# A change to a kernel

A Trainium2 kernel in Tile. Each change is traced through the code before it is run; then its result is given, and at the end why.

## The inputs

From the reference program:

~~~python
D_MODEL = 1024
BATCH = 1
SEQ = 1024
DEPTH = 1
DEC_BATCH = 8
DEC_SEQ = 4
PAST_LEN = 4096
PAGE_SIZE = 128
N_HEADS_A = 8
N_KV_A = 2
HD_A = 64
GROUP_A = N_HEADS_A // N_KV_A
WINDOW = 128
BLOCK = WINDOW
ROPE_THETA = 500000.0
ROPE_DIM = HD_A // 4
N_HEADS_R = 4
DK_R = 128
DV_R = 256
RET_CHUNK = 128
RET_THETA = 10000.0
D_FF = 3 * D_MODEL
CONV_W = 3
EPS = 1e-6
NEG_INF = -1e30
Q_A = N_HEADS_A * HD_A
KV_A = N_KV_A * HD_A
QK_R = N_HEADS_R * DK_R
V_R = N_HEADS_R * DV_R
D_IN = Q_A + 2 * KV_A + 2 * QK_R + 2 * V_R + 2 * D_MODEL
kernel_name = 'hybrid_swa_sink_retention_convffn_step'
_drawn_inputs = setup_inputs
def setup_inputs(seed: int = 0) -> dict:
    key = jax.random.key(seed)
    ks = jax.random.split(key, 20)
    F2 = 2 * D_FF
    def nrm(k, shape, scale):
        return jax.random.normal(k, shape, jnp.float32) * scale
    return {
        'x_prompt': nrm(ks[0], (BATCH, SEQ, D_MODEL), 1.0),
        'x_sample': nrm(ks[1], (DEC_BATCH, DEC_SEQ, D_MODEL), 1.0),
        'cache_k': nrm(ks[2], (DEPTH, DEC_BATCH, WINDOW, N_KV_A, HD_A), 1.0),
        'cache_v': nrm(ks[3], (DEPTH, DEC_BATCH, WINDOW, N_KV_A, HD_A), 1.0),
        'state_ret': nrm(ks[4], (DEPTH, DEC_BATCH, N_HEADS_R, DK_R, DV_R), 0.3),
        'state_conv': nrm(ks[5], (DEPTH, DEC_BATCH, CONV_W - 1, F2), 1.0),
        'w_in': nrm(ks[6], (DEPTH, D_MODEL, D_IN), D_MODEL ** -0.5),
        'attn_sinks': nrm(ks[7], (DEPTH, N_HEADS_A), 0.5),
        'w_a_proj': nrm(ks[8], (DEPTH, Q_A, D_MODEL), Q_A ** -0.5),
        'w_r_proj': nrm(ks[9], (DEPTH, V_R, D_MODEL), V_R ** -0.5),
        'w_o': nrm(ks[10], (DEPTH, D_MODEL, D_MODEL), D_MODEL ** -0.5),
        'g_pre_mix': 1.0 + nrm(ks[11], (DEPTH, D_MODEL), 0.05),
        'g_post_mix': 1.0 + nrm(ks[12], (DEPTH, D_MODEL), 0.05),
        'g_pre_ffn': 1.0 + nrm(ks[13], (DEPTH, D_MODEL), 0.05),
        'g_post_ffn': 1.0 + nrm(ks[14], (DEPTH, D_MODEL), 0.05),
        'w_up': nrm(ks[15], (DEPTH, D_MODEL, F2), D_MODEL ** -0.5),
        'conv_w': nrm(ks[16], (DEPTH, CONV_W, F2), CONV_W ** -0.5),
        'conv_b': nrm(ks[17], (DEPTH, F2), 0.01),
        'w_down': nrm(ks[18], (DEPTH, D_FF, D_MODEL), D_FF ** -0.5),
    }
def setup_inputs(seed=0):
    import zlib
    import numpy as np
    out = dict(_drawn_inputs(seed))
    spreads = {}
    factors = {'attn_sinks': 22.64, 'conv_b': 6.899}
    for name, (base, spread) in spreads.items():
        noise = np.random.default_rng([zlib.crc32(name.encode()), seed]).standard_normal(out[name].shape)
        drawn = base * np.exp(spread * noise) if base else spread * noise
        out[name] = __import__('jax').numpy.asarray(drawn.astype(out[name].dtype))
    for name, factor in factors.items():
        out[name] = (out[name] * factor).astype(out[name].dtype)
    return out
~~~

## The kernel

This version passes the check below. Parts that the changes do not touch are left out, as marked.

~~~python
import itertools
import numpy as np
from contextlib import ExitStack
import concourse.bass as bass
import concourse.tile as tile
from concourse import mybir
from concourse.masks import make_identity
F32 = mybir.dt.float32
F32R = mybir.dt.float32r
U32 = mybir.dt.uint32
AF = mybir.ActivationFunctionType
ALU = mybir.AluOpType
AX = mybir.AxisListType
PSUM = bass.MemoryType.PSUM
DRAM = bass.MemoryType.DRAM
P = 128
D = 1024
KD = D // P
SEQ = 1024
NB = 8
DB, DS = 8, 4
NS = DB * DS
T = NS + SEQ
SMP = 8
CHUNKS = [(0, 288), (288, 384), (672, 384)]
CTILES = [(8, 0, 1), (2, 3, 4), (5, 6, 7)]
LCHUNKS = [(0, 416), (416, 384), (800, 256)]
LTILES = [(8, 0, 1, 2), (3, 4, 5), (6, 7)]
PAST = 4096
DFF = 3072
F2 = 2 * DFF
NPAIR = DFF // P
SLICE = 4
EPS = 1e-6
NEG = -1e30
Q0, K0, V0, QR0, KR0, VR0, GR0, GA0, GM0 = (
    0, 512, 640, 768, 1280, 1792, 2816, 3840, 4864)
GAMMA = [1.0 - 2.0 ** (-5 - h) for h in range(4)]
DK_SCALE = 128.0 ** -0.5
def rows(tt):
    return NS if tt == SMP else P
def cols(tt):
    return slice(0, NS) if tt == SMP else slice(NS + P * tt, NS + P * tt + P)
def constants():
    f = np.float32
    pos = np.concatenate([np.tile(PAST + np.arange(DS), DB), np.arange(SEQ)]).astype(f)
# ... lines 47 to 55 left out
    rcos, rsin = np.cos(th).astype(f), np.sin(th).astype(f)
# ... lines 57 to 88 left out
A_SHUF = [i + 8 if i < 8 else (i - 8 if i < 16 else i) for i in range(32)]
R_SHUF = [i ^ 1 for i in range(32)]
NPRE = 3
N_T = 16
NGR = 3
NG1 = 3
NLAST = 2
A11, A12, A22, S1, S2, S3, S4 = range(7)
PORD = (A11, A12, S2, S3, A22, S1, S4)
HW = T // 4
ROWS_A22 = [(0, NS), (NS, P), (NS + P, HW - NS - P), (2 * HW + 8, P), (2 * HW + 8 + P, P)]
ROWS_S4 = [(HW, P), (HW + P, P), (2 * HW - 8, 16)]
LASTP = [(0, 136, [(3 * HW, 8), (3 * HW + 8, P)]), (136, 128, [(3 * HW + 136, P)])]
NU = 6 * DB
UW = NU + 2 + SEQ
def trunk(ctx, tc, I, O):
    nc = tc.nc
    mult, add, sub = ALU.mult, ALU.add, ALU.subtract
    V, S, G, TE = nc.vector, nc.scalar, nc.gpsimd, nc.tensor
    ld, st = nc.sync, nc.gpsimd
    def pool(name, bufs=1, stack=None, side="right", **kw):
        if stack is not None:
            kw.update(side=side, reuse_waits="tile")
        return (stack or ctx).enter_context(tc.tile_pool(name=name, bufs=bufs, **kw))
    w_in, w_up, w_down = I["w_in"][0], I["w_up"][0], I["w_down"][0]
# ... lines 114 to 116 left out
    gm_d = dram.tile([2 * KD, P, T], F32, name="gm_d")
    a_d = dram.tile([KD, P, T], F32, name="a_d")
    z_d = dram.tile([4, P, 7, 2, HW], F32, name="z_d")
    r_d = dram.tile([4, 1, P, KD, 2 * P], F32, name="r_d")
    new_d = dram.tile([2, NS, P], F32, name="new_d")
    x2_d = dram.tile([NB + 1, P, D], F32, name="x2_d")
    h_d = dram.tile([NPAIR, P, T], F32, name="h_d")
    t_d = dram.tile([NPAIR // 2, P, 4, 2, HW], F32, name="t_d")
    s_d = dram.tile([4, 3, P, KD, 2 * P], F32, name="s_d")
    cst = pool("cst")
    sml = pool("sml", 4)
    wraw = pool("wraw", 2)
    wsp = pool("wsp", 3)
    x_stack, t_stack, ps_stack, tr_stack, at_stack = (ExitStack() for _ in range(5))
    xpool = pool("xpool", stack=x_stack, side="left")
    tpool = pool("tpool", N_T, stack=t_stack, side="left")
    def ppool(name, bufs, stack):
        return pool(name, bufs, stack=stack, side="left", space=PSUM)
    pmm = ppool("pmm", 2, ps_stack)
    pa = ppool("pa", 3, ps_stack)
    pb = ppool("pb", 2, ps_stack)
    pc1 = ppool("pc1", 1, ps_stack)
    def TT(name, shape=(P, T), dt=F32):
        return tpool.tile(list(shape), dt, name=name, tag="T")
    gt_stack, rt_stack, ph_stack = ExitStack(), ExitStack(), ExitStack()
    gpool = pool("gpool", 2, stack=gt_stack)
    rpool = pool("rpool", 3, stack=rt_stack)
    def RT(name):
        return rpool.tile([P, 384], F32, name=name, tag="rope")
    def GT(name):
        return gpool.tile([P, 384], F32, name=name, tag="stage")
    def pin(ins):
        tc.keep_in_program_order(ins)
    PIN = [False]
    def pinned(ins):
        if PIN[0]:
            pin(ins)
    def psum(pl, tag, dt=F32):
        return pl.tile([P, 512], dt, name="ps_" + tag, tag=tag)
    def ps_mm():
        return psum(pmm, "mm")
    def ps_a(dt=F32):
        return psum(pa, "a", dt)
    def ps_b(dt=F32):
        return psum(pb, "b", dt)
    def ps_c(dt=F32):
        return psum(pc1, "c", dt)
    def ps_8(j=0):
        return psum(p8, "mt"[j])
    def ps_t():
        return ps_8(1)
    ident = cst.tile([P, P], F32, name="ident")
    make_identity(nc, ident)
    mhalf = cst.tile([P, 16], F32, name="mhalf")
    G.memset(mhalf, -0.5)
    X = (xpool.tile([P, KD, T], F32R, name="xh"), xpool.tile([P, KD, T], F32R, name="xl"))
    def f32(ap):
        return ap.bitcast(F32)
    def ew(eng, out, in0, in1, op):
        if eng is V:
            pinned(V.scalar_tensor_tensor(out=out, in0=in0, scalar=1.0, in1=in1, op0=mult, op1=op))
        else:
            eng.tensor_tensor(out=out, in0=in0, in1=in1, op=op)
    def split(hi, lo, src, eng=None):
        pinned(S.copy(out=hi, in_=src))
        ew(eng or V, lo, src, f32(hi), sub)
    def weights(k, n, parts, where=None, eng=None, later=None):
        raw = wraw.tile([P, k, n], F32, name="w_raw", tag="raw")
        for dst, src in parts:
            ld.dma_start(out=dst(raw), in_=src)
        if where is not None:
            tag = {"tag": "T"} if where is tpool else {"bufs": 2}
            hi = where.tile([P, k, n], F32R, name="w_hiT", **tag)
            lo = where.tile([P, k, n], F32R, name="w_loT", **tag)
        else:
            hi = wsp.tile([P, k, n], F32R, name="w_hi", tag="hi")
            lo = wsp.tile([P, k, n], F32R, name="w_lo", tag="lo")
# ... lines 194 to 199 left out
        return hi, lo
    def wcols(w, c0, n, r0=0, k=KD, **kw):
        src = w[r0:r0 + k * P, c0:c0 + n].rearrange("(k p) n -> p k n", p=P)
        return weights(k, n, [(lambda r: r, src)], **kw)
    def mm3(ps, wh, wl, xh, xl, start, stop, **kw):
        TE.matmul(ps, wh, xh, start=start, stop=False, **kw)
        TE.matmul(ps, wh, xl, start=False, stop=False, **kw)
        TE.matmul(ps, wl, xh, start=False, stop=stop, **kw)
    def sample_cols(t):
        for i in range(2):
            G.tensor_copy(out=t[:, :, NS * i:NS * i + NS], in_=X[i][:, :, 0:NS])
    def halves_of(t):
        return t.rearrange("p (j x c) -> p j x c", j=2, x=2)
    def actX(k, c0, n):
        return X[0][:, k, c0:c0 + n], X[1][:, k, c0:c0 + n]
    def gemm_chunk(w, act, c0, n, nk=KD, n0=0, ps=None):
        wh, wl = w
        ps = ps_mm() if ps is None else ps
        for k in range(nk):
            xh, xl = act(k, c0, n)
            mm3(ps[:, :n], wh[:, k, n0:n0 + P], wl[:, k, n0:n0 + P], xh, xl, k == 0, k == nk - 1)
        return ps[:, :n]
    def gemm(w, act, evac, nk=KD, n0=0):
        for ci, (c0, n) in enumerate(CHUNKS):
            evac(ci, c0, n, gemm_chunk(w, act, c0, n, nk, n0))
    def rsqrt_mean(ss, n, r, c):
        ms = sml.tile([P, 16], F32, name="ms")
        pinned(V.tensor_scalar(out=ms[:r, :c], in0=ss, scalar1=1.0 / n, scalar2=EPS, op0=mult, op1=add))
        rs = sml.tile([P, 16], F32, name="rs")
        G.tensor_tensor(out=rs[:r, :c], in0=ms[:r, :c], in1=mhalf[:r, :c], op=ALU.pow)
        return rs[:r, :c]
    def quad_sums(w, d, m, pt, kk, q):
        q = q[:, :, :2 * P]
        for u in range(2):
            r0, c0 = 1024 * pt + 512 * kk, (m + 4 * u) * P
            pin(ld.dma_start(out=q[:, :, u * P:u * P + P],
                             in_=w[r0:r0 + 512, c0:c0 + P].rearrange("(k p) n -> p k n", p=P)))
        a11, a12, a21, a22 = (q[:, r::2, u * P:u * P + P] for u in range(2) for r in range(2))
        ew(V, a22, a21, a22, add)
        ew(V, a21, a11, a21, sub)
        ew(V, a11, a22, a11, sub)
        ew(V, a12, a12, a11, sub)
        st.dma_start(out=d[m, pt, :, 4 * kk:4 * kk + 4], in_=q)
    def down_sums(n, q):
        quad_sums(w_down, s_d, n // 6, n // 2 % 3, n % 2, q)
    def quad_weights(raw, w, d, p, c, pt):
# ... lines 246 to 254 left out
        hi = wsp.tile([P, KD, P], F32R, name="w_hi", tag="hi")
        lo = wsp.tile([P, KD, P], F32R, name="w_lo", tag="lo")
        split(hi, lo, raw)
        return hi, lo
    def load_x(dst, tt):
        return ld.dma_start(out=dst, in_=xs_in if tt == SMP else xp[tt * P:(tt + 1) * P, :])
    def to_X(src, tt, psf, qs=None):
        n, c = rows(tt), cols(tt)
        per = min(KD, 512 // n)
        for q in range(KD // per) if qs is None else qs:
            ps = psf()
            for k in range(per):
                TE.transpose(ps[:, k * n:(k + 1) * n],
                             src[:, (per * q + k) * P:(per * q + k + 1) * P], ident[:n, :n])
            v = ps[:, :per * n].rearrange("p (k t) -> p k t", k=per)
            split(X[0][:, per * q:per * q + per, c], X[1][:, per * q:per * q + per, c], v)
    def bcast(vec, name):
        t = TT(name, (P, D))
        ld.dma_start(out=t, in_=vec.partition_broadcast(P))
        return t
    def rope(ps, c0, n, mask, cosT, sinT, out):
        sh = RT("sh")
        V.stream_shuffle(sh[:, :n], ps, mask)
        t1 = RT("t1") if out is None else out
        V.tensor_tensor(out=t1[:, :n], in0=ps, in1=cosT[:, c0:c0 + n], op=mult)
        V.tensor_tensor(out=sh[:, :n], in0=sh[:, :n], in1=sinT[:, c0:c0 + n], op=mult)
        V.tensor_tensor(out=t1[:, :n], in0=t1[:, :n], in1=sh[:, :n], op=add)
        return t1[:, :n]
    def norm_load(tt):
        xt = (TT("xt", (P, D)) if tt in (SMP, 0, 1) else p0.tile([P, D], F32, name="xt", bufs=2))[:rows(tt)]
        pin(load_x(xt, tt))
        return xt
    def norm_square(xt):
        n = xt.shape[0]
        xn = p0.tile([P, D], F32, name="xn", bufs=3)[:n]
        ss = sml.tile([P, 1], F32, name="ss")[:n]
        pinned(S.activation(xn, xt, AF.Square, accum_out=ss))
        return xn, ss
    def norm_scale(xn, xt, r, g, n=slice(0, D)):
        pinned(V.scalar_tensor_tensor(out=xn[:, n], in0=xt[:, n], scalar=r, in1=g, op0=mult, op1=mult))
    def norm_in(tt, xt=None):
        n = rows(tt)
        xt = norm_load(tt) if xt is None else xt
        xn, ss = norm_square(xt)
        norm_scale(xn, xt, rsqrt_mean(ss, D, n, 1), g_pre[:n])
        PIN[0] = False
        to_X(xn, tt, ps_a)
    attp = pool("attp", 1, stack=at_stack)
    p0 = pool("p0", 1, stack=ph_stack)
    g_row = p0.tile([1, D], F32, name="g_row")
    one = p0.tile([1, P], F32, name="one")
    V.memset(one, 1.0)
    x8 = norm_load(SMP)
    pin(ld.dma_start(out=g_row, in_=I["g_pre_mix"][0].partition_broadcast(1)))
    x0, x1 = norm_load(0), norm_load(1)
    g_pre = p0.tile([P, D], F32, name="g_pre")
# ... lines 311 to 314 left out
    kv8 = attp.tile([P, 2, 2, P], F32, name="kv8")
    kT8 = attp.tile([P, NS], F32, name="kT8")
    qs8 = attp.tile([P, 2, 4, NS], F32, name="qs8")
    G.memset(qs8, 0.0)
    halves = (slice(0, 64), slice(64, 128))
    def ev_k(ci, c0, n, ps):
        t = rope(ps, c0, n, A_SHUF, acos, asin, None)
        for v in range(2):
# ... lines 323 to 327 left out
        if ci != 1:
# ... lines 329 to 333 left out
            S.copy(out=kv8[:, 0, 1 - ci // 2, :], in_=ps2[:, :P])
    def ev_v(ci, c0, n, ps):
        t = RT("vT")[:, :n]
        S.copy(out=t, in_=ps)
# ... lines 338 to 352 left out
    def q_weights(j, **kw):
        def src(c0):
            return w_in[:, c0:c0 + 64].rearrange("(k p) n -> p k n", p=P)
        return weights(KD, P, [(lambda r: r[:, :, 0:64], src(64 * j)),
                               (lambda r: r[:, :, 64:128], src(256 + 64 * j))], **kw)
    def ev_q(j):
        def ev(ci, c0, n, ps):
            t = rope(ps, c0, n, A_SHUF, acos, asin, None)
            for v in range(2):
                a, b = halves[v], halves[1 - v]
                q = qS[j][v]
                S.activation(q[a, c0:c0 + n], t[a], AF.Copy, scale=0.125)
                V.scalar_tensor_tensor(out=q[b, c0:c0 + n], in0=t[a], scalar=0.125,
                                       in1=f32(q[a, c0:c0 + n]), op0=mult, op1=sub)
                if ci == 0:
                    S.activation(qs8[a, v, j, :], t[a, 0:NS], AF.Copy, scale=0.125)
        return ev
    def ev_gm(m):
        def ev(ci, c0, n, ps):
            t = GT("gstage")[:, :n]
            S.copy(out=t, in_=ps)
            st.dma_start(out=gm_d[m, :, c0:c0 + n], in_=t)
        return ev
    kS = [[TT("kS%d%d" % (s, v), dt=F32R) for v in range(2)] for s in range(2)]
    vS = [TT("vS%d" % v, (P, NB, P), F32R) for v in range(2)]
    qS = [[TT("qS%d%d" % (j, v), dt=F32R) for v in range(2)] for j in range(2)]
# ... lines 379 to 384 left out
    for t, nm in ((acos, "acos"), (asin, "asin")):
        for b in (0, 64):
            ld.dma_start(out=t[b:b + 16], in_=I[nm])
    PIN[0] = True
    hs = (slice(0, 512), slice(512, D))
    def gain(hf):
        pin(S.copy(out=g_pre[:, hs[hf]], in_=gps[hf]))
    xn8, ss8 = norm_square(x8)
    r8 = rsqrt_mean(ss8, D, NS, 1)
# ... lines 394 to 412 left out
    for tt in CTILES[1]:
        norm_in(tt)
    units.append((q_weights(0, eng=G), ev_q(0)))
    units.append((q_weights(1, where=tpool, eng=G), ev_q(1)))
    for ci, (c0, n) in enumerate(CHUNKS):
        for tt in CTILES[2] if ci == 1 else ():
            norm_in(tt)
        for w, ev in units:
            ev(ci, c0, n, gemm_chunk(w, actX, c0, n))
    ph_stack.close()
    ap = pool("ap", 1, stack=ph_stack)
    def AT(name, shape, dt=F32, **kw):
        return ap.tile(list(shape), dt, name=name, **kw)
    up = AT("up", (P, 2, P), U32)
    tri = AT("tri", (P, 1, P))
    dS = [AT("dS%d" % v, (P, NB - 1, P), F32R) for v in range(2)]
    dv = AT("dv", (P, NB - 1, P), tag="ph", bufs=2)
    V.tensor_tensor(out=dv, in0=vraw[:, 1:], in1=vraw[:, :NB - 1], op=sub)
    for v in range(2):
        a, b = halves[v], halves[1 - v]
        split(dS[v][:, :, a], dS[v][:, :, b], dv[:, :, a])
    negt = AT("negt", (P, 1, 1))
    ld.dma_start(out=up, in_=I["up"])
    ld.dma_start(out=tri, in_=I["tri"])
    G.memset(negt, NEG)
    sink = AT("sink", (P, 8))
    sinkc = AT("sinkc", (P, 2))
    sinks = I["attn_sinks"][0]
    ld.dma_start(out=sink, in_=sinks.partition_broadcast(P))
    for g in range(4):
        G.tensor_copy(out=sinkc[32 * g:32 * g + 32, :], in_=sink[32 * g:32 * g + 32, g::4])
    for s, nm in enumerate("kv"):
        st.dma_start(out=O[nm + "_prompt"][0, 0].rearrange("r k d -> r (k d)"), in_=kv8[:, s, 0, :])
        dst = O[nm + "_sample"][0].rearrange("b r k d -> b r (k d)")
        st.dma_start(out=new_d[s], in_=kv8[:NS, s, 1, :])
        st.dma_start(out=dst[:, P - DS:P, :], in_=new_d[s].rearrange("(b t) c -> b t c", t=DS))
    def attn_pair(jp, blk):
        c = cols(blk)
        comb = AT("comb", (P, 4, P + 1), bufs=2)
        G.tensor_copy(out=comb[:, :, P:].rearrange("p (v j) o -> p v (j o)", v=2),
                      in_=sink.rearrange("p (v a j) -> p a v j", v=2, a=2)[:, jp])
        for v in range(2):
            ps = ps_a().rearrange("p (j s) -> p j s", j=2)
            kc = slice(c.start - P, c.stop) if blk else slice(c.start, c.stop + P)
            for jj in range(2):
                q = qS[2 * jp + jj][v][:, c]
                for s in range(2):
                    TE.matmul(ps[:, jj, :], q, kS[s][v][:, kc], start=s == 0, stop=s == 1)
            cj = comb[:, 2 * v:2 * v + 2, :P]
            cur = ps[:, :, P:] if blk else ps[:, :, :P]
            S.copy(out=cj, in_=cur)
            V.copy_predicated(out=cj, mask=up, data=ps[:, :, :P] if blk else negt.broadcast_to([P, 2, P]))
        negm = sml.tile([P, 4], F32, name="negm")
        V.tensor_reduce(out=negm, in_=comb, axis=AX.X, op=ALU.max, negate=True)
        den = sml.tile([P, 4], F32, name="den")
        for h in range(4):
            S.activation(comb[:, h, :], comb[:, h, :], AF.Exp, bias=negm[:, h:h + 1],
                         accum_out=den[:, h:h + 1])
        V.reciprocal(out=den, in_=den)
        for h in range(4):
            S.mul(comb[:, h, :P], comb[:, h, :P], den[:, h:h + 1])
        pt = ps_b()
        for h in range(4):
            TE.transpose(pt[:, h * P:(h + 1) * P], comb[:, h, :P], ident)
        ph = AT("ph", (P, 2, 4, P), F32R, bufs=2)
        split(ph[:, 0], ph[:, 1], pt.rearrange("p (h q) -> p h q", h=4))
        if blk:
            pc = AT("pc", (P, 2, 4, P), F32R, bufs=2)
            for s in range(2):
                V.tensor_tensor(out=pc[:, s], in0=f32(ph[:, s]), in1=tri.broadcast_to([P, 4, P]), op=mult)
        po = ps_c().rearrange("p (v g q) -> p v g q", v=2, g=2)
        tmp = AT("pvt", (P, 2, P))
        for v in range(2):
            ops = [(vS[v][:, blk - 1, :], ph), (dS[v][:, blk - 1, :], pc)] if blk else [(vS[v][:, 0, :], ph)]
            for i, (w, pr) in enumerate(ops):
                for s in range(2):
                    TE.matmul(po[:, v], w, pr[:, s, 2 * v:2 * v + 2, :],
                              start=i == 0 and s == 0, stop=i == len(ops) - 1 and s == 1)
            a, b = halves[v], halves[1 - v]
            S.copy(out=tmp[a], in_=po[b, v])
            V.tensor_tensor(out=tmp[a], in0=po[a, v], in1=tmp[a], op=add)
        for jj in range(2):
            split(qS[2 * jp + jj][0][:, c], qS[2 * jp + jj][1][:, c], tmp[:, jj])
    for j in range(2, 4):
        qS.append([TT("qS%d%d" % (j, v), dt=F32R) for v in range(2)])
    for blk in range(NB):
        attn_pair(0, blk)
    for m in range(NG1):
        gemm(wcols(w_in, GA0 + m * P, P), actX, ev_gm(m))
    for j in (2, 3):
        gemm(q_weights(j), actX, ev_q(j))
    for blk in range(NB):
        attn_pair(1, blk)
    for m in range(NG1, 4):
        gemm(wcols(w_in, GA0 + m * P, P), actX, ev_gm(m))
    smask, cvt, ckT = TT("smask"), TT("cvt", (P, DB, P)), TT("ckT", (P, DB * P))
    ld.dma_start(out=smask, in_=I["smask"])
    ld.dma_start(out=cvt, in_=I["cache_v"][0].rearrange("b r k d -> r b (k d)"))
    ld.dma_start(out=ckT, in_=I["ckT"])
    o8 = AT("o8", (P, P), tag="o8")
    pT9 = AT("pT9", (P, P), tag="pvt")
    G.memset(pT9, 0.0)
    for v in range(2):
        sc = TT("sc", (P, T + 1))
        lq = qs8[:, v].rearrange("p g t -> p (g t)")
        for c0, n, rhs in ((0, 512, ckT[:, 0:512]), (512, 512, ckT[:, 512:]), (SEQ, NS, kT8)):
            ps = ps_a()
            TE.matmul(ps[:, :n], lq, rhs, start=True, stop=True)
            V.tensor_tensor(out=sc[:, c0:c0 + n], in0=ps[:, :n], in1=smask[:, c0:c0 + n], op=add)
        G.tensor_copy(out=sc[:, T:], in_=sinkc[:, v:v + 1])
        negm = sml.tile([P, 1], F32, name="negm8")
        V.tensor_reduce(out=negm, in_=sc, axis=AX.X, op=ALU.max, negate=True)
        den = sml.tile([P, 4], F32, name="den")[:, :1]
        S.activation(sc, sc, AF.Exp, bias=negm, accum_out=den)
        V.reciprocal(out=den, in_=den)
        V.tensor_scalar(out=sc, in0=sc, scalar1=den, scalar2=None, op0=mult)
        pT = AT("pT", (P, DB, P), tag="pc", bufs=2)
        for q in range(2):
            ps = ps_b()
            for i in range(4):
                TE.transpose(ps[:, i * P:(i + 1) * P], sc[:, (4 * q + i) * P:(4 * q + i + 1) * P], ident)
            S.copy(out=pT[:, 4 * q:4 * q + 4, :], in_=ps.rearrange("p (b q) -> p b q", q=P))
        ps = ps_b()
        TE.transpose(ps[:NS, :P], sc[:, SEQ:T], ident)
        S.copy(out=pT9[:NS, :], in_=ps[:NS, :P])
        a = halves[v]
        po = ps_c()
        for b in range(DB):
            TE.matmul(po[a, :P], cvt[:, b, a], pT[:, b, :], start=b == 0, stop=False)
        TE.matmul(po[a, :P], kv8[:, 1, 1, a], pT9, start=False, stop=True)
        S.copy(out=o8[a], in_=po[a, :P])
    for j in range(4):
        split(qS[j][0][:, 0:NS], qS[j][1][:, 0:NS], o8[:, NS * j:NS * j + NS])
    ph_stack.close()
    wap = pool("wap", 1, stack=ph_stack)
    ta = {p: [wap.tile([P, 2, 2, HW], F32R, name="ta%d%d" % (p, i)) for i in range(2)]
          for p in (S2, S3, A22)}
    def head_sums(kk):
        a, b = ([[f32(halves_of(qS[u][i]))[:, :, x] for x in range(2)] for i in range(2)]
                for u in (kk, kk + 2))
        t1, t3, t2, t4 = (t.rearrange("p (q j c) -> p q j c", q=2, j=2)[:, q]
                          for t in (TT("ts"), TT("ts")) for q in range(2))
        for t, (h1, h0), (l1, l0) in ((t1, (a[0][1], a[0][0]), (a[1][1], a[1][0])),
                                      (t3, (b[0][1], a[0][1]), (b[1][1], a[1][1]))):
            ew(V, t, h1, h0, sub)
            ew(V, t4, l1, l0, sub)
            ew(V, t, t, t4, add)
        split(*(halves_of(q)[:, :, 1] for q in qS[kk]), t1)
        ew(V, t2, b[0][1], t1, sub)
        ew(V, t2, t2, b[1][1], add)
        ew(V, t4, b[0][0], t2, sub)
        ew(V, t4, t4, b[1][0], add)
        for p, t in ((S2, t2), (S3, t3), (A22, t4)):
            split(ta[p][0][:, kk], ta[p][1][:, kk], t)
    for kk in range(2):
        head_sums(kk)
    for m in range(4, KD + NGR):
        gemm(wcols(w_in, GA0 + m * P, P), actX, ev_gm(m))
    def a_op(p, j, kk):
        if p in ta:
            return [t[:, kk, j] for t in ta[p]]
        r, half = {A11: (0, 0), A12: (1, 0), S1: (0, 1), S4: (1, 1)}[p]
        return [halves_of(t)[:, j, half] for t in qS[2 * r + kk]]
    def a_load(m):
        raw = wraw.tile([P, 4, 2, P], F32, name="w_raw", tag="raw")
        for u in range(2):
            for d in range(2):
                c0 = (m + 4 * u) * P
                src = w_a[256 * d:256 * d + 256, c0:c0 + P].rearrange("(g d) n -> d g n", d=64)
                ld.dma_start(out=raw[64 * d:64 * d + 64, :, u], in_=src)
        return raw
    def a_weights(raw):
        (a11, a12), (a21, a22) = ([raw[:, 2 * k:2 * k + 2, u] for k in range(2)] for u in range(2))
        s1, s2 = (wap.tile([P, 2, P], F32, name="s%d" % q) for q in range(2))
        n, two = 0, None
        def sp(src):
            nonlocal n, two
            if n % 2 == 0:
                nm = ("hi", "lo")[n // 2 % 2]
                two = wsp.tile([P, 2, 2, 2, P], F32R, name="w_" + nm, tag=nm)
            t = two[:, n % 2]
            n += 1
            split(t[:, 0], t[:, 1], src)
            return t
        yield sp(a11)
        ew(V, s1, a21, a22, add)
        ew(V, s2, s1, a11, sub)
        yield sp(s2)
        yield sp(a12)
        ew(V, a21, a11, a21, sub)
        yield sp(a21)
        yield sp(a22)
        yield sp(s1)
        ew(V, a12, a12, s2, sub)
        yield sp(a12)
    def a_pair(m):
        ws = a_weights(a_load(m))
        gts, cs = [], []
        for u in range(2):
            gt = TT("gm")
            ld.dma_start(out=gt, in_=gm_d[m + 4 * u])
            S.activation(gt, gt, AF.Sigmoid)
            gts.append(gt)
        cs = [TT("ca") for _ in range(2)]
        bk = {}
        for p in (A11, S2, A12, S3, A22, S1, S4):
            t = next(ws)
            for j in range(2):
                b, first = {A11: (0, True), A12: (0, False), S2: (1, True), S3: (1, False),
                            A22: (2, True), S1: (3, True), S4: (3, False)}[p]
                if first:
                    bk[b, j] = (ps_mm, ps_b, ps_a, ps_a)[b]()[:, :HW]
                ps = bk[b, j]
                for kk in range(2):
                    xh, xl = a_op(p, j, kk)
                    mm3(ps, t[:, 0, kk], t[:, 1, kk], xh, xl, first and kk == 0, kk == 1,
                        skip_group_check=not first)
                c11, c12, c21, c22 = (halves_of(c)[:, j, x] for c in cs for x in range(2))
                if p == A11:
                    S.copy(out=c22, in_=ps)
                elif p == S2:
                    V.tensor_tensor(out=c12, in0=ps, in1=c22, op=add)
                elif p == A12:
                    S.copy(out=c11, in_=ps)
                elif p == S3:
                    V.tensor_tensor(out=c22, in0=ps, in1=c22, op=add)
                elif p == A22:
                    V.tensor_tensor(out=c21, in0=ps, in1=c22, op=add)
                elif p == S1:
                    V.tensor_tensor(out=c22, in0=ps, in1=c22, op=add)
                else:
                    V.tensor_tensor(out=c12, in0=ps, in1=c12, op=add)
            if p in (S1, S4):
                u = int(p == S1)
                ew(V, cs[u], cs[u], gts[u], mult)
                st.dma_start(out=a_d[m + 4 * u], in_=cs[u])
    for m in range(4):
        a_pair(m)
    rcos, rsin = TT("rcos"), TT("rsin")
    ld.dma_start(out=rcos, in_=I["rcos"])
    ld.dma_start(out=rsin, in_=I["rsin"])
    def ret_qk(h):
        out = []
        for nm, base in (("qr", QR0), ("kr", KR0)):
            t = TT(nm)
            def ev(ci, c0, n, ps):
                rope(ps, c0, n, R_SHUF, rcos, rsin, t[:, c0:c0 + n])
            gemm(wcols(w_in, base + P * h, P), actX, ev)
            out.append(t)
        return out
    for nm in "kv":
        pin(st.dma_start(out=O[nm + "_sample"][0].rearrange("b r k d -> b r (k d)")[:, 0:P - DS, :],
                         in_=I["cache_" + nm][0].rearrange("b r k d -> b r (k d)")[:, DS:P, :]))
    ph_stack.close()
    at_stack.close()
    rp = pool("rp", 1, stack=ph_stack)
    def ST(name, shape, dt=F32, **kw):
        return rp.tile(list(shape), dt, name=name, **kw)
    osc = ST("osc", (P, 2, 4))
    kdec = ST("kdec", (P, 2, 4))
    bm = ST("bm", (P, DB))
    for nm, t in (("osc", osc), ("kdec", kdec), ("bm", bm)):
        ld.dma_start(out=t, in_=I[nm])
    xs8 = ST("xs8", (P, KD, 2 * NS), F32R)
    sample_cols(xs8)
    def rep(a):
        return a.rearrange("p (o t) -> p o t", o=1).broadcast_to([P, 4, NS])
    def z_sums(h, z, j):
        (b11, b12), (b21, b22) = ([halves_of(t)[:, j, x] for x in range(2)] for t in z)
        t1, t2, t3, t4 = (q[:, i] for q in (ST("zt", (P, 4, HW)),) for i in range(4))
        ew(V, t1, b12, b11, sub)
        ew(V, t3, b22, b12, sub)
        ew(V, t2, b22, t1, sub)
        ew(V, t4, b21, t2, sub)
        for i, t in enumerate((t1, t2, t3, t4)):
            st.dma_start(out=z_d[h, :, 3 + i, j], in_=t)
    for h in range(4):
        gL, gS = float(GAMMA[h] ** 128), float(GAMMA[h] ** 4)
        dm = ST("dm", (P, 2, P))
        ld.dma_start(out=dm, in_=I["dmask"][:, h])
        qr, kr = ret_qk(h)
        r8 = ST("r8", (P, 2, P))
        for i, t in enumerate((qr, kr)):
            S.copy(out=r8[:, i, :].rearrange("p (o t) -> p o t", o=4), in_=rep(t[:, 0:NS]))
        gt = [TT("gate%d" % e) for e in range(2)]
        for e in range(2):
            def ev(ci, c0, n, ps):
                S.activation(gt[e][:, c0:c0 + n], ps, AF.Silu)
            gemm(wcols(w_in, GR0 + 256 * h + P * e, P), actX, ev)
        vr = [[TT("vr", (P, 4, 256), F32R) for _ in range(2)] for _ in range(2)]
        v8 = ST("v8", (P, 256), F32R)
        wv = [wcols(w_in, VR0 + 256 * h, 256, 512 * i, 4) for i in range(2)]
        for tt in [SMP] + list(range(NB)):
            ps = ps_mm()[:, :256]
# ... lines 707 to 715 left out
            if tt == SMP:
                vs = ST("vs8", (P, 256), tag="o", bufs=3)[:NS]
                S.copy(out=vs, in_=ps[32:64])
                V.tensor_tensor(out=vs, in0=ps[0:32], in1=vs, op=add)
# ... lines 720 to 723 left out
            else:
                split(vr[0][tt // 4][:, tt % 4], vr[1][tt // 4][:, tt % 4], ps)
        def finish(o, tt):
            s, n, c = int(tt == SMP), rows(tt), cols(tt)
            g = osc[:n, s, h:h + 1]
            ssq = sml.tile([P, 1], F32, name="ss")[:n]
            junk = ST("junk_r", (P, 256), mybir.dt.bfloat16)[:n]
            S.activation(junk, o, AF.Square, scale=g, accum_out=ssq)
            r = rsqrt_mean(ssq, 256, n, 1)
            V.tensor_scalar(out=r, in0=r, scalar1=g, scalar2=None, op0=mult)
            V.tensor_scalar(out=o, in0=o, scalar1=r, scalar2=None, op0=mult)
            ps = ps_c()
            for e in range(2):
                TE.transpose(ps[:, e * P:e * P + n], o[:, e * P:(e + 1) * P], ident[:n, :n])
            for e in range(2):
                V.tensor_tensor(out=gt[e][:, c], in0=ps[:, e * P:e * P + n], in1=gt[e][:, c], op=mult)
        ps = ps_a()
        TE.matmul(ps[:, :P], r8[:, 1, :], r8[:, 0, :], start=True, stop=True)
        TE.transpose(ps[:, P:2 * P], r8[:, 1, :], ident)
        t8 = ST("t8", (P, 2, P), tag="o", bufs=3)
        V.tensor_tensor(out=t8[:, 0], in0=ps[:, :P], in1=dm[:, 1], op=mult)
        S.mul(t8[:, 1], ps[:, P:2 * P], kdec[:, 1, h:h + 1])
        h8 = ST("h8", (P, 3, P), F32R)
        S.copy(out=h8[:, 0:2], in_=t8)
        V.tensor_tensor(out=h8[64:, 0:2], in0=t8[64:], in1=f32(h8)[64:, 0:2], op=sub)
        S.copy(out=h8[:, 2], in_=r8[:, 0])
        V.tensor_tensor(out=h8[:, 2, NS:2 * NS], in0=r8[:, 0, NS:2 * NS], in1=f32(h8)[:, 2, NS:2 * NS],
                        op=sub)
# ... lines 752 to 780 left out
        V.tensor_tensor(out=os8[0:32], in0=os8[0:32], in1=t9[0:32], op=add)
# ... lines 782 to 828 left out
        st.dma_start(out=z_d[h, :, 2], in_=ho[:, :, 1])
    ZP = [(r, j, half) for j in range(2) for half in range(2) for r in range(2)]
    ZN = [0, 1, 2, 3, 4, 5, 6, 7, 0, 1, 2, 3, 6, 7]
    def z_place(n):
        r, j, half = ZP[ZN[n]]
        c = (2 * j + half) * HW
        return [x[:, 4 * r:4 * r + 4, c:c + HW] for x in X]
    def load_z(n, raw):
        if n >= 2 * len(PORD):
            return
        p, j = PORD[n // 2], n % 2
        op = {A11: 0, A12: 1, S4: 2, S1: 3, S2: 4, S3: 5, A22: 6}[p]
        nk = 3 if p in (A11, A12) else 4
        st.dma_start(out=raw[:, :nk], in_=z_d[:nk, :, op, j].rearrange("k p c -> p k c"))
        split(*(x[:, :nk] for x in z_place(n)), raw[:, :nk])
        if nk == 3:
            split(*(x[:, 3] for x in z_place(n)), halves_of(gt[op])[:, j, 0])
# ... lines 846 to 848 left out
    for ci, (c0, n) in enumerate(CHUNKS):
# ... lines 850 to 862 left out
    def load_zt(n):
        load_z(n, tr.tile([P, 4, HW], F32, name="t%d" % (n % 3)))
    for n in range(4, 8):
        load_zt(n)
    def merge(m, half):
        ga = [gpool.tile([P, 2, HW], F32, name=q) for q in ("g_in", "a_in")]
        for t, d in zip(ga, (gm_d[KD + m], a_d[m])):
            ld.dma_start(out=t, in_=halves_of(d)[:, :, half])
        S.activation(ga[0], ga[0], AF.Sigmoid)
        v = halves_of(Gr[m])[:, :, half]
        V.tensor_tensor(out=v, in0=v, in1=ga[0], op=mult)
        V.tensor_tensor(out=v, in0=v, in1=ga[1], op=add)
# ... lines 875 to 891 left out
    def merged_to_X(half):
        for j in range(2):
            c = (2 * j + half) * HW
            for k in range(KD):
                split(X[0][:, k, c:c + HW], X[1][:, k, c:c + HW], Gr[k][:, c:c + HW])
    wo, zb = [], {}
    for pi, p in enumerate(PORD):
        first = p not in (A12, S3, S4)
        for c in range(2):
            hi, lo = quad_weights(wraw.tile([P, KD, P], F32, name="w_raw", tag="raw"), w_r, r_d, p, c, 0)
# ... lines 902 to 925 left out
    def quad(j, r, half, a, b):
        c = (2 * j + half) * HW
        return [f32(x)[:, 4 * r:4 * r + 4, c + a:c + b] for x in X]
    def combos(j, a, b):
        b11, b12, b21, b22 = (quad(j, r, half, a, b) for r in range(2) for half in range(2))
        if j not in raws:
            raws[j] = [tr.tile([P, 4, HW], F32, name="t%d" % q) for q in range(3)]
        t2, t3, t = [x[:, :, a:b] for x in raws[j]]
        ew(V, t3, b22[0], b12[0], sub)
        ew(V, t, b22[1], b12[1], sub)
        ew(V, t3, t3, t, add)
        ew(V, t2, t3, b11[0], add)
        ew(V, t2, t2, b11[1], add)
        ew(V, t, b21[0], t2, sub)
        ew(V, t, t, b21[1], add)
    for tt in [0, 4, SMP, 1, 2, 3, 5, 6, 7]:
# ... lines 942 to 947 left out
        s2 = sml.tile([P, 2], F32, name="s2")[:r_]
# ... lines 949 to 965 left out
        V.tensor_tensor(out=s2[:, 0:1], in0=s2[:, 0:1], in1=s2[:, 1:2], op=add)
# ... lines 967 to 971 left out
        V.tensor_tensor(out=xt, in0=xt, in1=o, op=add)
        st.dma_start(out=x2_d[tt, :r_], in_=xt)
        s1 = sml.tile([P, 1], F32, name="ss")[:r_]
        S.activation(o, xt, AF.Square, accum_out=s1)
        r = rsqrt_mean(s1, D, r_, 1)
        V.scalar_tensor_tensor(out=o, in0=xt, scalar=r, in1=g_ffn[:r_], op0=mult, op1=mult)
# ... lines 978 to 987 left out
    u3p.tile([P, 208], F32, name="below_u", bufs=1)
    fup = pool("fup", 2, stack=f_stack, side="left")
    ex = {(p, j): epool.tile([P, 2, 4, HW], F32R, name="ex%d%d" % (p, j), tag="ex")
          for p, j in ((S2, 0), (S3, 0), (A22, 0), (S2, 1), (S3, 1), (A22, 1))}
    NSPL = [0]
    def w_split(src, eng):
        NSPL[0] += 1
        if NSPL[0] % 7 == 0:
            t = wsum.tile([P, 8, P], F32R, name="w7x")
        else:
            t = wsp.tile([P, 8, P], F32R, name="w7", tag=("hi", "lo")[NSPL[0] % 7 % 2])
        S.copy(out=t[:, 0:4], in_=src)
        ew(eng, t[:, 4:8], src, f32(t)[:, 0:4], sub)
        return t
    def up_weights(i):
        r = []
        for e, m in enumerate((i, NPAIR + i)):
            q = (2 * i + e) % 3
            raw = (u3p if q == 2 else wraw).tile([P, KD, P], F32, name="w_raw", tag="raw")
            ld.dma_start(out=raw, in_=w_up[:, m * P:m * P + P].rearrange("(k p) n -> p k n", p=P))
            r.append(raw)
        return r[0][:, 0:4], r[0][:, 4:8], r[1][:, 0:4], r[1][:, 4:8]
    def up_split(ws):
        a11, a12, a21, a22 = ws
        s1, s2 = [wsum.tile([P, 4, P], F32, name="s%d" % q) for q in range(2)]
# ... lines 1013 to 1023 left out
    def extra(j, a, b):
        t2, t3, t = [x[:, :, a:b] for x in raws[j]]
        for p, src in ((S2, t2), (S3, t3), (A22, t)):
            split(ex[p, j][:, 0, :, a:b], ex[p, j][:, 1, :, a:b], src)
    def t1(j, out, eng):
        t2, b22 = raws[j][0], quad(j, 1, 1, 0, HW)
        ew(eng, out, b22[0], t2, sub)
        ew(eng, out, out, b22[1], add)
    def to_b12(j, src):
        c = (2 * j + 1) * HW
        split(X[0][:, 0:4, c:c + HW], X[1][:, 0:4, c:c + HW], src)
    fconst = fcp.tile([P, 1056], F32, name="fconst")
# ... lines 1036 to 1038 left out
    ld.dma_start(out=fconst[:, :192], in_=I["cwT"])
    ld.dma_start(out=fconst[:, 192:960], in_=I["ctxT"])
    def xop(p, j, k):
        if (p, j) in ex:
            return ex[p, j][:, 0, k], ex[p, j][:, 1, k]
        r, half = {A11: (0, 0), A12: (1, 0), S1: (0, 1), S4: (1, 1)}[p]
        c = (2 * j + half) * HW
        return X[0][:, 4 * r + k, c:c + HW], X[1][:, 4 * r + k, c:c + HW]
    def smp(a):
        return a.rearrange("p (b t) -> p b t", t=DS)
    def u_dst(u, g, j, half):
        a = (2 * j + half) * HW
        return u[:, g, NU + 2 + max(a - NS, 0):NU + 2 + a + HW - NS]
    def u_tile(i):
        u = fup.tile([P, 2, UW], F32, name="u_ext")
        us = u[:, :, :NU].rearrange("p g (b x) -> p g b x", x=6)
        G.memset(u[:, :, NU:NU + 2], 0.0)
        for g in range(2):
            G.tensor_copy(out=us[:, g, :, 0:2], in_=csn[:, g, i, :].rearrange("p (b w) -> p b w", w=2))
        return u, us
    def evict(u, us, g, j, half, ps):
        if j == half == 0:
            S.copy(out=us[:, g, :, 2:6], in_=smp(ps[:, :NS]))
            ps = ps[:, NS:]
        S.copy(out=u_dst(u, g, j, half), in_=ps)
    ahead = {}
    def prepare(i):
        ws = up_split(up_weights(i))
        u, us = u_tile(i)
        ahead[i] = itertools.chain([next(ws) for _ in range(NPRE)], ws), u, us
# ... lines 1069 to 1102 left out
    XS = []
# ... lines 1104 to 1108 left out
    NH = 6 * len(PORD)
    def load_h(n):
# ... lines 1111 to 1120 left out
        raw = tr.tile([P, 4, HW], F32, name="t%d" % (n % 3))[:, :nk]
        st.dma_start(out=raw, in_=src[:nk].rearrange("k p c -> p k c"))
# ... lines 1123 to 1126 left out
    def conv(i, u, us):
# ... lines 1128 to 1130 left out
        cs = []
        for g in range(2):
            c = fp.tile([P, T], F32, name="c_out", bufs=3)
# ... lines 1134 to 1151 left out
        st.dma_start(out=h_d[i], in_=cs[1])
        g = hprev.pop()
        t23, t41 = (tr.tile([P, 4, HW], F32, name="t%d" % q) for q in range(2))
# ... lines 1155 to 1161 left out
    def eight(i):
        u, us = u_tile(i)
        for g in range(2):
            w = wcols(w_up, (g * NPAIR + i) * P, P)
            for j in range(2):
                for half in range(2):
                    ps = gemm_chunk(w, actX, (2 * j + half) * HW, HW, ps=ps_8(j))
                    evict(u, us, g, j, half, ps)
        return u, us
    plain = [eight(0)]
    extra(0, 0, HW)
    tmp = fp.tile([P, T], F32, name="c_out", bufs=3).rearrange("p (k x) -> p k x", k=4)
# ... lines 1174 to 1181 left out
    LOADS = {A11: (0, 1), S1: (2, 3), A12: (4, 5), S4: (6, 7)}
# ... lines 1183 to 1185 left out
    for i in range(len(plain), NPAIR):
# ... lines 1187 to 1192 left out
        if i < NPAIR - 2:
            down_sums(i - 2, tr.tile([P, 4, HW], F32, name="t2"))
        done = u
    def down_weights(p, c, pt):
        raw = (wraw if p == A11 and c == 0 else fd).tile([P, KD, P], F32, name="w_raw", tag="raw", bufs=2 if p == A11 and c == 0 else 4)
        return quad_weights(raw, w_down, s_d, p, c, pt)
    wfirst = [down_weights(A11, 0, pt) for pt in range(3)]
    conv(NPAIR - 1, *done)
    st.dma_start(out=O["conv_sT"], in_=fconst[:, 192:960])
    st.dma_start(out=O["conv_pT"], in_=fconst[:, 960:1056])
# ... lines 1203 to 1207 left out
    acc = {m: fd.tile([P, T], F32, name="acc%d" % m) for m in (4, 5, 6, 7, 0, 1, 2, 3)}
    def load_x2(r0, n):
        x2 = fd.tile([P, D], F32, name="x2", bufs=3)[:n]
        src = x2_d[SMP, :NS] if r0 == 0 else x2_d.rearrange("t p d -> (t p) d")[r0 - NS:r0 - NS + n]
        ld.dma_start(out=x2, in_=src)
        return x2
    def final(r0, n, x2, end=False):
        dst = ys if r0 == 0 else O["y_prompt"][0, r0 - NS:r0 - NS + n]
        y = fp.tile([P, D], F32, name="y", tag="c_out", bufs=3)[:n]
        s2 = sml.tile([P, 2], F32, name="s2")[:n]
# ... lines 1218 to 1225 left out
        V.tensor_tensor(out=s2[:, 0:1], in0=s2[:, 0:1], in1=s2[:, 1:2], op=add)
# ... lines 1227 to 1237 left out
    def norm(n, end=False):
        for _ in range(n):
            i = rdone[0]
            rdone[0] += 1
            final(*rws[i], x2s[i], end)
            if i + 3 < len(rws):
                x2s.append(load_x2(*rws[i + 3]))
    def C(m, u, j, half):
        c = (2 * j + half) * HW
        return acc[m + 4 * u][:, c:c + HW]
# ... lines 1248 to 1263 left out
        hi, lo = down_weights(p, c, pt) if w is None else w
# ... lines 1265 to 1278 left out
    for pi, p in enumerate(PORD[:-1]):
        if p == A22:
            g_pf = fd.tile([P, D], F32, name="g_pf")
# ... lines 1282 to 1307 left out
        V.tensor_tensor(out=c12, in0=banks[1, 1, 1], in1=c12, op=add)
# ... lines 1309 to 1314 left out
_INS = ["x_prompt", "x_sample", "cache_k", "cache_v", "state_ret", "state_conv", "w_in",
        "attn_sinks", "w_a_proj", "w_r_proj", "w_o", "g_pre_mix", "g_post_mix", "g_pre_ffn",
        "g_post_ffn", "w_up", "conv_w", "conv_b", "w_down"]
_OUTS = [("y_prompt", (1, 1024, 1024)), ("y_sample", (8, 4, 1024)),
# ... lines 1319 to 1322 left out
def build(arrays):
    import concourse.bacc as bacc
    nc = bacc.Bacc("TRN2", target_bir_lowering=False, num_devices=1)
    ins = {k: nc.dram_tensor("in_" + k, a.shape, mybir.dt.from_np(a.dtype),
                             kind="ExternalInput").ap() for k, a in arrays.items()}
    outs = {k: nc.dram_tensor("out_" + k, s, F32, kind="ExternalOutput").ap() for k, s in _OUTS}
    with tile.TileContext(nc, schedule_with_timeline_sim=True) as tc:
        with ExitStack() as ctx:
            trunk(ctx, tc, ins, outs)
    return nc
def lay_in(inputs):
    a = {k: np.ascontiguousarray(inputs[k]) for k in _INS}
    w = np.concatenate([a.pop("conv_w")[0], a.pop("conv_b")])
    a["cwT"] = np.ascontiguousarray(w.reshape(4, 2, NPAIR, P).transpose(3, 1, 0, 2).reshape(P, 192))
    c = a.pop("state_conv")[0].reshape(2 * DB, 2, NPAIR, P)
    a["ctxT"] = np.ascontiguousarray(c.transpose(3, 1, 2, 0).reshape(P, 768))
    a["ckT"] = np.ascontiguousarray(a["cache_k"][0].transpose(2, 3, 0, 1).reshape(P, DB * P))
    a.update(constants())
    return a
def lay_out(got):
    got["conv_prompt"] = got["conv_pT"].reshape(P, 2, F2 // P).transpose(1, 2, 0).reshape(1, 1, 2, F2)
    got["conv_sample"] = (got["conv_sT"].reshape(P, F2 // P, 2 * DB).transpose(2, 1, 0)
                          .reshape(1, DB, 2, F2))
    return tuple(np.ascontiguousarray(got[k]) for k in
                 ("y_prompt", "y_sample", "k_prompt", "v_prompt", "ret_prompt", "conv_prompt",
                  "k_sample", "v_sample", "ret_sample", "conv_sample"))
def kernel(**inputs):
    from concourse.bass_utils import run_bass_kernel_spmd
    arrays = lay_in(inputs)
    nc = build(arrays)
    r = run_bass_kernel_spmd(nc, [{"in_" + k: a for k, a in arrays.items()}], core_ids=[0])
    return lay_out({k: r.results[0]["out_" + k] for k, _ in _OUTS})
~~~

## The check

Each version is built for the chip and then run in the instruction-level simulator with its race detector on. The run must end, and the outputs must be finite and agree with the reference within bounds. A version can fail by a data race, a semaphore race, a deadlock, NaN or inf, wrong values, a read of memory that it has not written, or a refusal by the build. The simulator fills memory that was never written with NaN and refuses most reads of bytes that still belong to an earlier tile. Tile gives a tile its slot at its first write; tiles of one tag take their slots in the order in which the code first writes them, while other ready work may be reordered; a deadlock over slots is found when the kernel is built.

## Change 1, to the kernel above

~~~diff
--- before.py
+++ after.py
@@ -436,7 +436,7 @@
     ld.dma_start(out=tri, in_=I["tri"])
     G.memset(negt, NEG)
     sink = AT("sink", (P, 8))
-    sinkc = AT("sinkc", (P, 2))
+    sinkc = attp.tile([P, 2], F32, name="sinkc")
     sinks = I["attn_sinks"][0]
     ld.dma_start(out=sink, in_=sinks.partition_broadcast(P))
     for g in range(4):
@@ -505,6 +505,31 @@
         attn_pair(1, blk)
     for m in range(NG1, 4):
         gemm(wcols(w_in, GA0 + m * P, P), actX, ev_gm(m))
+    ta = {}
+    def head_sums(kk, j):
+        a, b = ([[f32(halves_of(qS[u][i]))[:, j, x] for x in range(2)] for i in range(2)]
+                for u in (kk, kk + 2))
+        ts = halves_of(TT("ts"))
+        t1, t3, t2, t4 = (ts[:, u, x] for u in range(2) for x in range(2))
+        for t, (h1, h0), (l1, l0) in ((t1, (a[0][1], a[0][0]), (a[1][1], a[1][0])),
+                                      (t3, (b[0][1], a[0][1]), (b[1][1], a[1][1]))):
+            ew(V, t, h1, h0, sub)
+            ew(V, t4, l1, l0, sub)
+            ew(V, t, t, t4, add)
+        split(*(halves_of(q)[:, j, 1] for q in qS[kk]), t1)
+        ew(V, t2, b[0][1], t1, sub)
+        ew(V, t2, t2, b[1][1], add)
+        ew(V, t4, b[0][0], t2, sub)
+        ew(V, t4, t4, b[1][0], add)
+        for p, t in ((S2, t2), (S3, t3), (A22, t4)):
+            split(ta[p][0][:, kk, j], ta[p][1][:, kk, j], t)
+    ph_stack.close()
+    ap = pool("ap2", 1, stack=ph_stack)
+    ta[S2] = [TT("ta%d%d" % (S2, i), (P, 2, 2, HW), F32R) for i in range(2)]
+    for p in (S3, A22):
+        ta[p] = [ap.tile([P, 2, 2, HW], F32R, name="ta%d%d" % (p, i)) for i in range(2)]
+    for kk in range(2):
+        head_sums(kk, 1)
     smask, cvt, ckT = TT("smask"), TT("cvt", (P, DB, P)), TT("ckT", (P, DB * P))
     ld.dma_start(out=smask, in_=I["smask"])
     ld.dma_start(out=cvt, in_=I["cache_v"][0].rearrange("b r k d -> r b (k d)"))
@@ -526,7 +551,7 @@
         S.activation(sc, sc, AF.Exp, bias=negm, accum_out=den)
         V.reciprocal(out=den, in_=den)
         V.tensor_scalar(out=sc, in0=sc, scalar1=den, scalar2=None, op0=mult)
-        pT = AT("pT", (P, DB, P), tag="pc", bufs=2)
+        pT = AT("pT", (P, T), tag="pc", bufs=2)[:, :SEQ].rearrange("p (b q) -> p b q", b=DB)
         for q in range(2):
             ps = ps_b()
             for i in range(4):
@@ -543,31 +568,23 @@
         S.copy(out=o8[a], in_=po[a, :P])
     for j in range(4):
         split(qS[j][0][:, 0:NS], qS[j][1][:, 0:NS], o8[:, NS * j:NS * j + NS])
-    ph_stack.close()
-    wap = pool("wap", 1, stack=ph_stack)
-    ta = {p: [wap.tile([P, 2, 2, HW], F32R, name="ta%d%d" % (p, i)) for i in range(2)]
-          for p in (S2, S3, A22)}
-    def head_sums(kk):
-        a, b = ([[f32(halves_of(qS[u][i]))[:, :, x] for x in range(2)] for i in range(2)]
-                for u in (kk, kk + 2))
-        t1, t3, t2, t4 = (t.rearrange("p (q j c) -> p q j c", q=2, j=2)[:, q]
-                          for t in (TT("ts"), TT("ts")) for q in range(2))
-        for t, (h1, h0), (l1, l0) in ((t1, (a[0][1], a[0][0]), (a[1][1], a[1][0])),
-                                      (t3, (b[0][1], a[0][1]), (b[1][1], a[1][1]))):
-            ew(V, t, h1, h0, sub)
-            ew(V, t4, l1, l0, sub)
-            ew(V, t, t, t4, add)
-        split(*(halves_of(q)[:, :, 1] for q in qS[kk]), t1)
-        ew(V, t2, b[0][1], t1, sub)
-        ew(V, t2, t2, b[1][1], add)
-        ew(V, t4, b[0][0], t2, sub)
-        ew(V, t4, t4, b[1][0], add)
-        for p, t in ((S2, t2), (S3, t3), (A22, t4)):
-            split(ta[p][0][:, kk], ta[p][1][:, kk], t)
     for kk in range(2):
-        head_sums(kk)
+        head_sums(kk, 0)
     for m in range(4, KD + NGR):
         gemm(wcols(w_in, GA0 + m * P, P), actX, ev_gm(m))
+    rcos, rsin = TT("rcos"), TT("rsin")
+    pin(ld.dma_start(out=rcos, in_=I["rcos"]))
+    pin(ld.dma_start(out=rsin, in_=I["rsin"]))
+    def ret_qk(h):
+        out = []
+        for nm, base in (("qr", QR0), ("kr", KR0)):
+            t = TT(nm)
+            def ev(ci, c0, n, ps):
+                rope(ps, c0, n, R_SHUF, rcos, rsin, t[:, c0:c0 + n])
+            gemm(wcols(w_in, base + P * h, P), actX, ev)
+            out.append(t)
+        return out
+    qk0 = ret_qk(0)
     def a_op(p, j, kk):
         if p in ta:
             return [t[:, kk, j] for t in ta[p]]
@@ -583,7 +600,7 @@
         return raw
     def a_weights(raw):
         (a11, a12), (a21, a22) = ([raw[:, 2 * k:2 * k + 2, u] for k in range(2)] for u in range(2))
-        s1, s2 = (wap.tile([P, 2, P], F32, name="s%d" % q) for q in range(2))
+        s1, s2 = (ap.tile([P, 2, P], F32, name="s%d" % q) for q in range(2))
         n, two = 0, None
         def sp(src):
             nonlocal n, two
@@ -609,8 +626,8 @@
         ws = a_weights(a_load(m))
         gts, cs = [], []
         for u in range(2):
-            gt = TT("gm")
-            ld.dma_start(out=gt, in_=gm_d[m + 4 * u])
+            gt = AT("gm", (P, T), tag="pc", bufs=2)
+            pin(ld.dma_start(out=gt, in_=gm_d[m + 4 * u]))
             S.activation(gt, gt, AF.Sigmoid)
             gts.append(gt)
         cs = [TT("ca") for _ in range(2)]
@@ -644,22 +661,10 @@
                     V.tensor_tensor(out=c12, in0=ps, in1=c12, op=add)
             if p in (S1, S4):
                 u = int(p == S1)
-                ew(V, cs[u], cs[u], gts[u], mult)
-                st.dma_start(out=a_d[m + 4 * u], in_=cs[u])
+                ew(V, gts[u], cs[u], gts[u], mult)
+                st.dma_start(out=a_d[m + 4 * u], in_=gts[u])
     for m in range(4):
         a_pair(m)
-    rcos, rsin = TT("rcos"), TT("rsin")
-    ld.dma_start(out=rcos, in_=I["rcos"])
-    ld.dma_start(out=rsin, in_=I["rsin"])
-    def ret_qk(h):
-        out = []
-        for nm, base in (("qr", QR0), ("kr", KR0)):
-            t = TT(nm)
-            def ev(ci, c0, n, ps):
-                rope(ps, c0, n, R_SHUF, rcos, rsin, t[:, c0:c0 + n])
-            gemm(wcols(w_in, base + P * h, P), actX, ev)
-            out.append(t)
-        return out
     for nm in "kv":
         pin(st.dma_start(out=O[nm + "_sample"][0].rearrange("b r k d -> b r (k d)")[:, 0:P - DS, :],
                          in_=I["cache_" + nm][0].rearrange("b r k d -> b r (k d)")[:, DS:P, :]))
@@ -690,7 +695,7 @@
         gL, gS = float(GAMMA[h] ** 128), float(GAMMA[h] ** 4)
         dm = ST("dm", (P, 2, P))
         ld.dma_start(out=dm, in_=I["dmask"][:, h])
-        qr, kr = ret_qk(h)
+        qr, kr = ret_qk(h) if h else qk0
         r8 = ST("r8", (P, 2, P))
         for i, t in enumerate((qr, kr)):
             S.copy(out=r8[:, i, :].rearrange("p (o t) -> p o t", o=4), in_=rep(t[:, 0:NS]))
~~~

### Trace

1. Hunks in order.
- a. `sinkc` moves from `ap` to `attp` (closed by `at_stack`).
- b. `head_sums(kk, j)` works on one j with one tag-T tile `ts`. `ap` closes, `ap2` opens. `ta[S2]` takes two T tiles, `ta[S3]` and `ta[A22]` go to `ap2`. The j=1 calls run before sample attention.
- c. `pT` becomes a (P, T) tile, tag `pc`, bufs 2, now in `ap2`.
- d. `wap` and the `ph_stack.close()` before it are removed. The j=0 calls follow sample attention. `rcos`, `rsin` (pinned loads) and `qk0` move ahead of `a_pair`.
- e. `s1`, `s2` go to `ap2`.
- f. `gm` leaves tag T for tag `pc`, with a pinned load.
- g. The product is written to `gts[u]` and stored from there.
- h. Head 0 uses `qk0`.

2. Hunk a. Does sample attention read anything from the closed `ap`? It reads `qs8`, `kT8`, `kv8` (all `attp`), `sinkc` (now `attp`), T tiles, `ident`, and `o8`, `pT9`, `pT`. `AT` looks up `ap` at call time, so those three come from `ap2`. `sinkc` is filled by `G.tensor_copy(out=sinkc[32 * g:32 * g + 32, :], in_=sink[...])` while `sink` is live. `up`, `tri`, `negt` and `dS` are read only in `attn_pair`, and `sink` there and in the `sinkc` copies; all of these precede the new close. `pT9` is fully written by `G.memset(pT9, 0.0)`.

3. Hunk b, columns. HW = 264 and T = 1056. j=0 covers columns 0–527 and j=1 covers 528–1055.
- Sample columns are 0–31, inside j=0, x=0. `split(qS[j][0][:, 0:NS], ...)` writes them before `head_sums(kk, 0)`.
- j=1 lies in `cols(3)` (416–543) to `cols(7)` (928–1055). Both `attn_pair` loops have written these into all four `qS` pairs by then.
- The in-place split writes `qS[kk]` columns 792–1055 for j=1 and 264–527 for j=0. Within a call, `a[.][1]` is last read for `t3`, which comes before the split. kk=0 touches `qS[0]`, `qS[2]`; kk=1 touches `qS[1]`, `qS[3]`.
- `t1, t3, t2, t4` are the four 264-column quarters of `ts`, each written before it is read.
- `ta[p][i][:, kk, j]` is (P, 264). The four calls fill all four (kk, j) cells before `a_op` reads them. A (P,2,2,264) tile is 4224 bytes, equal to a (P, T) tile.

4. Hunk c. `[:, :SEQ]` rearranged with b=8 gives (P, 8, 128), unit stride. Copies q=0,1 fill b 0–7, and the matmuls read only those. Columns 1024–1055 are untouched.

5. Hunks f, g, tag `pc` with two slots: pT(v=0), pT(v=1), then two `gm` per m.
- gm(0,0) and gm(0,1) wait for the `pT` matmuls, which do not depend on `a_pair`.
- For m=1 to 3, both wait for the `a_d` stores of m−1. Pair m−1 needs `a_load(m-1)` and its own gm loads, all earlier on the `ld` queue.
- The gm load writes all 1056 columns. `cs[1]` is complete at S1. `c12` reads the unmultiplied `cs[0]` and is finished at S4 before the multiply. `c22` is last read by others at A22. The stored product is the same value.
- `gm_d[0..7]` is written by the gemms for m = 0–10, all earlier.

6. Tag T, 16 slots, sample attention.
- Live throughout: `qS` 8, `ta[S2]` 2 = 10. `kS`, `vS`, `acos`, `asin` are finished.
- `ts`(kk=0) is first written before `ta[S2]`, and `ts`(kk=1) after; each dies inside its call.
- `smask`, `cvt`, `ckT` bring 13, and `sc` for v=0 and v=1 bring 15. The j=0 `ts` tiles need one slot at a time.
- The peak fits in 16.

7. Tag T, `a_pair`.
- `qS[0]`, `qS[1]` are read through `a_op` for A11 and S1, and `qS[2]`, `qS[3]` for A12 and S4, in every m. All 8 stay live to m=3.
- `ta[S2]` 2 gives 10. `rcos`, `rsin` live to `ret_qk(3)`: 12. `qr`, `kr` of `qk0` live into the h=0 trip: 14.
- `ca` twice gives 16, exactly N_T. Within one pair both are needed together: `c22` at A11 takes slot 15, `c12` at S2 takes slot 16.
- For m=1, `c22` at A11 needs a free slot. `cs[1]` of m=0 is last read by `ew(V, gts[u], cs[u], gts[u], mult)` at S1, `cs[0]` at S4. Neither waits on pair 1. The same holds for m=2 and m=3.
- First-write order is rcos, rsin, qr, kr, ca…, then gate0 of h=0. Since that order is kept within a tag, the gate tiles cannot take a slot ahead of a `ca`.
- `ret_qk(0)` needs only `X`, `wsp`, `wraw`, `rpool`, `ps_mm` and its four slots, which it takes ahead of `a_pair` in code order, so it cannot wait on `a_pair`.
- `a_weights` uses `wsp`, not T.
- The count is 16 only if no T tile from the omitted lines 379–384 and 394–412 is still live. The printed names `acos`, `asin`, `vraw` and the `where=tpool` weights have last reads well before this point.

8. Pinned loads. `rcos` and `rsin` wait on the `ld` queue for T slots, which come from `sc`, `ts`, `smask`, `cvt`, `ckT`. Their releases depend on loads of the same tag that are first written earlier, and on compute that needs no later load. The pinned gm loads follow them, and the pinned cache copies are DRAM to DRAM on `st`. What `keep_in_program_order` ties beyond program order, the Trainium skill does not say; every pinned wait found points backwards in the program.

9. Space on the right side, `ap2` per partition.
- `ta` 4×4224 = 16896; `pc` 2×4224 = 8448; `o8` 512; `pvt` 512; `s0`, `s1` 2048. Total 28416 bytes.
- Old `ap`: `up` 1024, `tri` 512, `dS` 2×3584 = 7168, `ph` 2×4096 = 8192, `pc` 8192, `comb` 2×2064 = 4128, `pvt` 1024, `o8` 512, small tiles about 100. About 30850 bytes.
- Old `wap`: 6×4224 + 2048 = 27392.
- `ap2` sits where `ap` sat, over `attp`, with the same pools open, and is about 2.4 KB smaller. `attp` grows by one small tile while `ap` loses `o8` and `sinkc`, so the peak does not rise.

10. Operands. F32R is written to `ta` through `split`, by ScalarE copy and VectorE, SBUF to SBUF, all from partition 0. `ew(V, gts, cs, gts)` has two SBUF inputs starting in the same quadrant, with output equal to in1 exactly. `rope` reads PSUM as one input per instruction. No PSUM pool or bank use is altered; `ret_qk(0)` takes `ps_mm` slots in program order and frees them before `a_pair` holds `bk[0, j]`.

11. Hunk h and pool reuse. `qk0` is in `tpool`, unaffected by `ph_stack.close()` and `at_stack.close()`. The closure `ev` is consumed inside `ret_qk`. `ap2` is opened with `reuse_waits="tile"`, which orders the early `ta[S3]` writes over the bytes of `ap`. The removed close of the old phase is replaced by that one.

12. Weighing. No certain fault was found. The riskiest place is the T tag at exactly 16 live tiles in `a_pair`; it is closed by `gt = AT("gm", (P, T), tag="pc", bufs=2)` and by the multiply that frees `cs[u]` without a store. The next risk is the early read of `qS` for j=1, closed by columns 528–1055 excluding `0:NS`. A slot deadlock from pinning is the remaining possibility. The version is expected to pass.

Verdict before the run: it passes the check (chance of passing: 77 in 100).

### Result

The version passed the check.

## Why change 1 passed

A near version deadlocked:

~~~text
DeadlockException: Deadlock detected!
Tile w_raw_3821 (needed by I-3822, InstDMACopy from kernel.py::599) is waiting for a slot of tag 'raw' of pool 'wraw' (bufs=2); all of that tag's slots are held by w_raw_3527, w_raw_3674.
Tile ca_3392 (needed by I-3405, InstTensorCopy from kernel.py::649) is waiting for a slot of tag 'T' of pool 'tpool' (bufs=16); all of that tag's slots are held by gm_3385, gm_3388, kr_3283, qS00_142, qS01_143, qS10_144, qS11_145, qS20_871, qS21_872, qS30_873, qS31_874, qr_3186, rcos_3182, rsin_3183, ta40_2365, ta41_2366.
[cut]
~~~

From that version to this one:

~~~diff
--- before.py
+++ after.py
@@ -552,5 +552,5 @@
         V.reciprocal(out=den, in_=den)
         V.tensor_scalar(out=sc, in0=sc, scalar1=den, scalar2=None, op0=mult)
-        pT = AT("pT", (P, DB, P), tag="pc", bufs=2)
+        pT = AT("pT", (P, T), tag="pc", bufs=2)[:, :SEQ].rearrange("p (b q) -> p b q", b=DB)
         for q in range(2):
             ps = ps_b()
@@ -627,5 +627,5 @@
         gts, cs = [], []
         for u in range(2):
-            gt = TT("gm")
+            gt = AT("gm", (P, T), tag="pc", bufs=2)
             pin(ld.dma_start(out=gt, in_=gm_d[m + 4 * u]))
             S.activation(gt, gt, AF.Sigmoid)
@@ -662,6 +662,6 @@
             if p in (S1, S4):
                 u = int(p == S1)
-                ew(V, cs[u], cs[u], gts[u], mult)
-                st.dma_start(out=a_d[m + 4 * u], in_=cs[u])
+                ew(V, gts[u], cs[u], gts[u], mult)
+                st.dma_start(out=a_d[m + 4 * u], in_=gts[u])
     for m in range(4):
         a_pair(m)
~~~

The tight place is tag `T` of `tpool`, `N_T = 16`, during `a_pair`. The eight `qS` tiles are read by `a_op` up to the last m. The change adds `ta[S2]` (2), `rcos`, `rsin` and the `qk0` pair, which gives 14. The two `ca` tiles are both live in one pair, since S2 reads `c22` and writes `c12`, so the tag is full at 16.

The line that keeps it there is `gt = AT("gm", (P, T), tag="pc", bufs=2)`. The near version has `gt = TT("gm")`. Its message lists exactly those 14 tiles plus `gm_3385` and `gm_3388` as holders, with `ca_3392` waiting. The rule comes from the check and the message: a tile gets its slot at its first write and tiles of one tag are first written in code order; a holder keeps its slot until its last access. Both `gm` loads come before `ca`, and a `gm` is last read by the multiply with `cs[u]`, which needs a `ca`: a cycle. The `w_raw_3821` wait likely follows from it. The build found this deadlock, so no program existed.

In the original kernel `TT("gm")` fitted: `ta` was in `wap` and `rcos`, `rsin`, `qr`, `kr` came later, so 8 + 2 + 2 = 12.

On a chip. No chip run of this version is shown, and a pass in the simulator leaves that open.

The trace in hindsight. Step 7 decided it: its count of 14 holders matches the message's list, and `ca` twice gives 16. That list also settles step 7's doubt about left-out tiles still holding slots. Step 8's doubt on pinning is settled for this build.

Step 12 is false in "closed … by the multiply that frees `cs[u]` without a store": a store from `cs[u]` also frees it, only later; the count depends on the `gm` line (variant not run).

Step 9 holds: by printed lines `ap` without `o8` and `sinkc` falls from about 30850 to about 30340 bytes while `attp` gains 32, so the peak does not rise; the build accepted it.

Step 11 guessed what `reuse_waits="tile"` orders; step 6 rested on left-out lines for `acos`, `asin`.

To carry over. When a change moves tiles of a shared tag earlier or makes them live longer, list by name every tile of that tag live at the fullest point and compare with `bufs`. Check especially whether a tile first written earlier can only be released by a reader that needs a later tile of the same tag.
